# A change to a kernel

A Trainium2 kernel in Tile. Each change is traced through the code before it is run; then its result is given, and at the end why.

## The inputs

From the reference program:

~~~python
D_MODEL = 1024
BATCH = 1
SEQ = 2048
DEPTH = 1
EPS = 1e-6
N_HEADS_ATT = 8
N_KV_HEADS = 2
HEAD_DIM_ATT = 64
GROUP_SIZE = N_HEADS_ATT // N_KV_HEADS
WINDOW = 128
BLOCK = 128
N_HEADS_M = 4
HEAD_DIM_M = 128
CHUNK = 128
CONV_WIDTH = 3
ATT_Q = N_HEADS_ATT * HEAD_DIM_ATT
ATT_KV = N_KV_HEADS * HEAD_DIM_ATT
M_W = N_HEADS_M * HEAD_DIM_M
MIX_WIDTH = ATT_Q + M_W
N_GATES = 4 * N_HEADS_M
IN_SIZES = [ATT_Q, ATT_KV, ATT_KV, M_W, M_W, M_W, M_W, N_GATES]
IN_COLS = int(sum(IN_SIZES))
IN_SPLITS = [int(s) for s in np.cumsum(IN_SIZES)[:-1]]
D_FF = ((8 * D_MODEL // 3 + 255) // 256) * 256
N_MOD = 6
kernel_name = "hymba_style_attn_mlstm_encoder_layer"
_drawn_inputs = setup_inputs
def setup_inputs(seed: int = 0) -> dict:
    key = jax.random.key(seed)
    ks = jax.random.split(key, 20)
    nrm = lambda k, shape, scale: jax.random.normal(k, shape, jnp.float32) * scale
    gain = lambda k, shape: 1.0 + 0.02 * jax.random.normal(k, shape, jnp.float32)
    fb = jnp.linspace(3.0, 6.0, N_HEADS_M, dtype=jnp.float32)
    b_gates = jnp.concatenate([
        nrm(ks[8], (DEPTH, N_HEADS_M), 0.1),
        fb + nrm(ks[9], (DEPTH, N_HEADS_M), 0.1),
        nrm(ks[10], (DEPTH, N_HEADS_M), 0.1),
        fb + nrm(ks[11], (DEPTH, N_HEADS_M), 0.1),
    ], axis=-1)
    return {
        "x": nrm(ks[0], (BATCH, SEQ, D_MODEL), 1.0),
        "c": nrm(ks[1], (BATCH, D_MODEL), 1.0),
        "w_mod": nrm(ks[2], (DEPTH, D_MODEL, N_MOD * D_MODEL), D_MODEL ** -0.5),
        "b_mod": nrm(ks[3], (DEPTH, N_MOD * D_MODEL), 0.02),
        "g_norm1": gain(ks[4], (DEPTH, D_MODEL)),
        "w_in": nrm(ks[5], (DEPTH, D_MODEL, IN_COLS), D_MODEL ** -0.5),
        "conv_w": nrm(ks[6], (DEPTH, CONV_WIDTH, 2 * M_W), CONV_WIDTH ** -0.5),
        "conv_b": nrm(ks[7], (DEPTH, 2 * M_W), 0.02),
        "b_gates": b_gates,
        "sink": nrm(ks[12], (DEPTH, N_HEADS_ATT), 0.5),
        "g_attn_out": gain(ks[13], (DEPTH, ATT_Q)),
        "g_mlstm_out": gain(ks[14], (DEPTH, M_W)),
        "w_out": nrm(ks[15], (DEPTH, MIX_WIDTH, D_MODEL), MIX_WIDTH ** -0.5),
        "g_norm2": gain(ks[16], (DEPTH, D_MODEL)),
        "w_ffn_in": nrm(ks[17], (DEPTH, D_MODEL, 2 * D_FF), D_MODEL ** -0.5),
        "w_ffn_out": nrm(ks[18], (DEPTH, D_FF, D_MODEL), D_FF ** -0.5),
        "g_final": gain(ks[19], (D_MODEL,)),
    }
def setup_inputs(seed=0):
    import zlib
    import numpy as np
    out = dict(_drawn_inputs(seed))
    spreads = {}
    factors = {'g_norm1': 6.535,
     'conv_b': 200.0,
     'sink': 8.0,
     'g_attn_out': 63.798,
     'g_mlstm_out': 100.645,
     'g_norm2': 13.715,
     'g_final': 22.283}
    for name, (base, spread) in spreads.items():
        noise = np.random.default_rng([zlib.crc32(name.encode()), seed]).standard_normal(out[name].shape)
        drawn = base * np.exp(spread * noise) if base else spread * noise
        out[name] = __import__('jax').numpy.asarray(drawn.astype(out[name].dtype))
    for name, factor in factors.items():
        out[name] = (out[name] * factor).astype(out[name].dtype)
    return out
~~~

## The kernel

This version passes the check below. Parts that the changes do not touch are left out, as marked.

~~~python
import math
from collections import deque
from contextlib import ExitStack
from itertools import islice
import concourse.bass as bass
import concourse.tile as tile
from concourse import mybir
from concourse.masks import make_identity
from concourse._compat import with_exitstack
F32 = mybir.dt.float32
F32R = mybir.dt.float32r
BF16 = mybir.dt.bfloat16
I32 = mybir.dt.int32
AF = mybir.ActivationFunctionType
ALU = mybir.AluOpType
MUL, ADD, SUB, MAX, MIN = ALU.mult, ALU.add, ALU.subtract, ALU.max, ALU.min
PSUM = bass.MemoryType.PSUM
DRAM = bass.MemoryType.DRAM
P = 128
T = 2048
D = 1024
KT = D // P
NT = T // P
NB = T // 512
DFF = 2816
HA, KV, HD = 8, 2, 64
# ... lines 27 to 31 left out
def hybrid_layer_kernel(
    ctx: ExitStack, tc: tile.TileContext,
    x, c, w_mod, b_mod, g_norm1, w_in, conv_w, conv_b, b_gates, sink,
    g_attn_out, g_mlstm_out, w_out, g_norm2, w_ffn_in, w_ffn_out, g_final, out,
):
    nc = tc.nc
    pe, dve, act, pool, sp = nc.tensor, nc.vector, nc.scalar, nc.gpsimd, nc.sync
    x, out = x[0], out[0]
    w_mod, w_in, w_out = w_mod[0], w_in[0], w_out[0]
    w_ffn_in, w_ffn_out = w_ffn_in[0], w_ffn_out[0]
    cp = ctx.enter_context(tc.tile_pool(name="const", bufs=1))
    dp = ctx.enter_context(tc.tile_pool(name="dram", bufs=1, space=DRAM))
    pp = ctx.enter_context(tc.tile_pool(name="psum", bufs=2, space=PSUM))
    def bank(tag, name):
        return pp.tile([P, 512], F32, tag=tag, name=name, bufs={"g": 2, "a": 2, "b": 1, "c": 2, "d": 1}[tag])
    def mm3(o, lh, ll, rh, rl, first, last):
        pe.matmul(o, lh, rh, start=first, stop=False)
        pe.matmul(o, lh, rl, start=False, stop=False)
        pe.matmul(o, ll, rh, start=False, stop=last)
    vst_d = dp.tile([T, KV, 2, HD], F32, name="vst_d")
    vaug_d = dp.tile([T, HM, 129], F32, name="vaug_d")
    qk_d = dp.tile([2, HM, NB, P, 512], F32, name="qk_d")
    qst_d = dp.tile([HA, P, T], F32, name="qst_d")
    kst_d = dp.tile([KV, 2, P, T], F32, name="kst_d")
    mxa_d = dp.tile([NT, 512, P], F32, name="mxa_d")
    mxm_d = dp.tile([HM, NT, P, P], F32, name="mxm_d")
    og_d = dp.tile([NT, HM, P, P], F32, name="og_d")
    x1_d = dp.tile([T, D], F32, name="x1_d")
    st_d = dp.tile([2, P], F32, name="st_d")
# ... lines 61 to 66 stand in the diff
    dve.memset(ones_r.bitcast(F32), 1.0)
    ones = ones_r.bitcast(F32)
    cols = cp.tile([P, 112], F32, name="cols")
    sc_col = cp.tile([P, KT], F32, name="sc_col")
    mod = cp.tile([P, 6, KT], F32, name="mod")
    gs1 = cp.tile([P, KT], F32, name="gs1")
    gs2 = cp.tile([P, KT], F32, name="gs2")
    cvw = cp.tile([P, 3, KT], F32, name="cvw")
# ... lines 75 to 85 stand in the diff
        dve.tensor_scalar(hh, vv, -0.5, None, MUL)
        for _ in range(3):
            dve.tensor_tensor(a, y, y, MUL)
            dve.tensor_tensor(a, a, hh, MUL)
            dve.scalar_tensor_tensor(y, a, 1.5, y, ADD, MUL)
        return y
    fill = deque()
    def pull(n=1):
        while n > 0 and fill:
            if next(fill[0], None) is None:
                fill.popleft()
            else:
                n -= 1
    def finish_fill(g):
        while any(f is g for f in fill):
            pull()
    def split(src, hi, lo):
        act.activation(hi, src, AF.Copy)
        dve.tensor_tensor(lo, src, hi.bitcast(F32), SUB)
    xs, s2s = ExitStack(), ExitStack()
    hp = ctx.enter_context(tc.tile_pool(name="big", bufs=1, side="left"))
    def big(i, name, shape=(P, 2, 512), dt=F32R):
        return hp.tile(list(shape), dt, tag=f"big{i}", name=name)
    class Kt:
        def __init__(self, n, name):
            self.t = [[big(8 * n + 4 * z + i, name) for i in range(4)] for z in range(2)]
# ... lines 112 to 133 stand in the diff
    wm_slots = deque(range(8, 16))
    def load_mod(m, z):
        r = []
        for k in range(0, KT, 2):
            w = big(wm_slots[0], "wmod", (P, 2, 512), F32)
            wm_slots.rotate(-1)
            sp.dma_start(w, w_mod[k * P:(k + 2) * P, m * D + z * 512:m * D + (z + 1) * 512]
                         .rearrange("(k p) c -> p k c", p=P))
            r.append(w)
        return r
    def mod_sum(pl, m, z, ws_, n_pe):
        acc = pl.tile([P, 512], F32, tag="macc", name="macc")
        for k in range(n_pe, KT):
            w = ws_[k // 2][:, k % 2, :]
# ... lines 148 to 151 left out
        if n_pe:
            ps = bank("b", "modrow")
            for k in range(n_pe):
                pe.matmul(ps[:1, :], sc_col[:, k:k + 1], ws_[k // 2][:, k % 2, :], start=k == 0, stop=False)
            pe.matmul(ps[:1, :], ones[:, 0:1], acc, start=False, stop=True)
            row = pl.tile([1, 512], F32, tag="mrow", name="mrow", bufs=1)
            act.activation(row, ps[:1, :], AF.Copy)
            ps = bank("b", "modps")
            for k in range(4):
                pe.matmul(ps[:, k:k + 1], row[:, k * P:(k + 1) * P], ones[:1, 0:1], start=True, stop=True)
        else:
            ps = bank("d", "modps")
# ... lines 164 to 166 left out
    def mod_bias(m, z, ps):
        o = O_BM + m * KT + 4 * z
        dve.tensor_tensor(mod[:, m, 4 * z:4 * z + 4], ps[:, :4], cols[:, o:o + 4], ADD)
    wslots = deque()
    def load_w(src, shape, gate=None):
        pl, i = wslots[0]
        wslots.rotate(-1)
        r = pl.tile([P, D], F32, tag="wraw", name="wraw", bufs=1)
        hi = pl.tile([P, D], F32R, tag=f"w{i}h", name="whi", bufs=1)
        lo = pl.tile([P, D], F32R, tag=f"w{i}l", name="wlo", bufs=1)
        v = lambda t: t.rearrange("p (a b) -> p a b", a=shape[0])
        sp.dma_start(v(r), src)
        if gate is not None:
            pool.tensor_tensor(v(r), v(r), gate, MUL)
        act.activation(hi, r, AF.Copy)
        pool.tensor_tensor(lo, r, hi.bitcast(F32), SUB)
        return v(hi), v(lo)
# ... lines 184 to 193 stand in the diff
        rows = s1.tile([112, P], F32, name="rows", bufs=1)
        sp.dma_start(c8, c.rearrange("o (a b) -> (o a) b", b=P))
        wm = {(1, 0): load_mod(1, 0)}
        for src, o, n in ((c, O_C, 8), (g_norm1, O_G1, 8), (g_norm2, O_G2, 8), (conv_b, O_CB, 8),
                          (conv_w[0], O_CW, 24), (b_mod, O_BM, 48), (g_attn_out, O_GA, 4), (g_mlstm_out, O_GM, 4)):
            sp.dma_start(rows[o:o + n, :], src.rearrange("o (a b) -> (o a) b", b=P))
        ps = bank("a", "colps")
        pe.transpose(ps[:, :KT], c8, ident[:KT, :KT])
        cc8 = s1.tile([P, KT], F32, name="cc8", bufs=1)
        th = s1.tile([P, KT], F32, name="th", bufs=1)
        dve.tensor_copy(cc8, ps[:, :KT])
        act.activation(th, cc8, AF.Tanh, scale=0.5)
        dve.scalar_tensor_tensor(sc_col, th, 1.0, cc8, ADD, MUL)
        dve.tensor_scalar(sc_col, sc_col, 0.5, None, MUL)
        ps = bank("a", "colps")
        pe.transpose(ps[:, :112], rows, ident[:112, :112])
        dve.tensor_copy(cols, ps[:, :112])
        dve.tensor_scalar(cvw, cols[:, O_CW:O_CW + 24].rearrange("p (j k) -> p j k", j=3), 0.5, None, MUL)
        dve.tensor_scalar(cvb, cols[:, O_CB:O_CB + KT], 0.5, None, MUL)
# ... lines 213 to 218 left out
        bg = s1.tile([P, 16], F32, name="bg", bufs=1)
        sp.dma_start(bg, b_gates[0].partition_broadcast(P))
        def load_x(n):
            r = []
            for i in range(4):
                t = (big(20 + 4 * n + i, "xt", (P, D), F32) if n in (1, 2) else
                     s1.tile([P, D], F32, tag="x4", name="xt", bufs=4))
                sp.dma_start(t, x[(4 * n + i) * P:(4 * n + i + 1) * P, :])
                r.append(t)
            return r
        NA, NV = 272, 384
        wh = sw.tile([P, KT, NA + NV], F32R, name="wnh", bufs=1)
        wl = sw.tile([P, KT, NA + NV], F32R, name="wnl", bufs=1)
        BD = (slice(0, 4), slice(4, 8))
        def start_mod(z):
# ... lines 234 to 236 left out
            for m, n_pe in ((1, 0), (0, 4)):
                mod_sum(s1, m, z, wm[m, z], n_pe)
            dve.scalar_tensor_tensor(gs1[:, BD[z]], mod[:, 1, BD[z]], 1.0, cols[:, O_G1 + 4 * z:O_G1 + 4 * z + 4], ADD, MUL)
        def load_nat(z):
            w4 = w_in[z * 512:(z + 1) * 512].rearrange("(k p) c -> p k c", p=P)
            r = [big(16 + 4 * z, "wnr", (P, 4, 144), F32)] + [big(17 + 4 * z + i, "wnr", (P, 2, 512), F32) for i in range(2)]
# ... lines 243 to 247 left out
        def split_nat(z, r):
            ks = BD[z]
            act.activation(wh[:, ks, :144], r[0], AF.Copy)
            dve.tensor_tensor(wl[:, ks, :144], r[0], wh[:, ks, :144].bitcast(F32), SUB)
            for i in range(4):
                k, v = 4 * z + i, r[1 + i // 2][:, i % 2]
                act.activation(wh[:, k, 144:], v, AF.Copy)
                (pool, dve)[i % 2].tensor_tensor(wl[:, k, 144:], v, wh[:, k, 144:].bitcast(F32), SUB)
        def norm1(n, xt):
            hT.append(Kt(n, f"hT{n}"))
            return norm_block(s1, xt, gs1, mod[:, 0, :], hT[n])
        def nat_mm(n, i, pa, pv, ks):
            for o, cs in ((pa[:, :NA], slice(0, NA)), (pv[:, :NV], slice(NA, NA + NV))):
                for k in ks:
                    lh, ll = (hT[n](s, k, slice(i * P, (i + 1) * P)) for s in (0, 1))
                    mm3(o, lh, ll, wh[:, k, cs], wl[:, k, cs], k == 0, k == KT - 1)
        gn = cp.tile([P, 2, 2, HM, NT], F32, name="gn")
        bgv = bg.rearrange("p (d y h) -> p y d h", d=2, y=2)
        xts = [load_x(0)]
        start_mod(0)
# ... lines 268 to 274 stand in the diff
        start_mod(1)
        split_nat(1, wn[1])
        deque(g0, 0)
        xts += [load_x(1), load_x(2)]
        for n in range(NB):
            if n + 1 < NB:
                deque(norm1(n + 1, xts[n + 1] if n < 2 else load_x(3)), 0)
            else:
                xs.close()
                wp = ctx.enter_context(tc.tile_pool(name="w", bufs=1, side="left", reuse_waits="tile"))
                wslots.extend([(wp, 0), (wp, 1)])
                w_first = proj_cols(C_KM)
            for i in range(4):
                tt = 4 * n + i
                if n == 0 and i < 3:
                    pa, pv = ops[i]
                    nat_mm(n, i, pa, pv, range(4, KT))
                else:
                    pa, pv = bank("g", "pa"), bank("a", "pv")
                    nat_mm(n, i, pa, pv, range(KT))
                vs = sw.tile([P, KV, 2, HD], F32R, tag="vs", name="vs", bufs=1)
                va = sw.tile([P, HM, 129], F32, tag="va", name="va")
                pav = pa[:, :128].rearrange("p (k d) -> p k d", k=KV)
                act.activation(vs[:, :, 0, :], pav, AF.Copy)
                dve.tensor_tensor(vs[:, :, 1, :], pav, vs[:, :, 0, :].bitcast(F32), SUB)
                dve.tensor_tensor(gn[:, :, :, :, tt], pa[:, 128:144].rearrange("p (d y h) -> p y d h", d=2, y=2), bgv, ADD)
                act.activation(va[:, 0, :128], pa[:, 144:272], AF.Copy)
                act.activation(va[:, 1:, :128], pv[:, :384].rearrange("p (h d) -> p h d", d=128), AF.Copy)
                pool.memset(va[:, :, 128:129], 1.0)
# ... lines 304 to 309 stand in the diff
                pe.matmul(ps, w[i == 2][:, k, :], hT[n](i == 1, k), start=(k == 0 and i == 0),
                          stop=(k == KT - 1 and i == 2))
                yield True
    def conv_tile(j, h, w=None):
        w = w or proj_cols((C_QM, C_KM)[j] + h * P)
        kk = j * HM + h
        w0, w1, w2 = (cvw[:, i, kk:kk + 1] for i in range(3))
        edge = s2.tile([P, 2 * NB], F32, tag="edge", name="edge")
        prev = None
        def finish(a, n):
            t = s2.tile([P, 512], F32, tag="ctanh", name="ctanh")
            act.activation(t, a, AF.Tanh)
            dve.scalar_tensor_tensor(a, t, 1.0, a, ADD, MUL)
            sp.dma_start(qk_d[j, h, n], a)
        for n in range(NB):
            ps = bank("g", "gps")
            yield from proj_mm(ps, w, n)
            a = s2.tile([P, 512], F32, tag="cacc", name="cacc", bufs=3)
            act.activation(a, ps, AF.Identity, bias=cvb[:, kk:kk + 1], scale=w1)
            act.activation(edge[:, 2 * n:2 * n + 2], ps[:, 0:512:511], AF.Copy)
            dve.scalar_tensor_tensor(a[:, 1:], ps[:, :511], w0, a[:, 1:], MUL, ADD)
            dve.scalar_tensor_tensor(a[:, :511], ps[:, 1:], w2, a[:, :511], MUL, ADD)
            if prev is not None:
                dve.scalar_tensor_tensor(a[:, 0:1], edge[:, 2 * n - 1:2 * n], w0, a[:, 0:1], MUL, ADD)
                dve.scalar_tensor_tensor(prev[:, 511:512], edge[:, 2 * n:2 * n + 1], w2, prev[:, 511:512], MUL, ADD)
                finish(prev, n - 1)
            prev = a
        finish(prev, NB - 1)
    def qk_att(pl, tags, j):
        w = proj_cols(C_QA + j * P)
        for n in range(NB):
            ps = bank("g", "gps")
            yield from proj_mm(ps, w, n)
            ts = slice(n * 512, (n + 1) * 512)
            hi = pl.tile([P, 512], F32R, tag=tags[0][0], name="qhi", bufs=tags[0][1])
            lo = pl.tile([P, 512], F32R, tag=tags[1][0], name="qlo", bufs=tags[1][1])
            s = 0.125 if j < 4 else 1.0
            act.activation(hi, ps, AF.Copy, scale=s)
            dve.scalar_tensor_tensor(lo, ps, s, hi.bitcast(F32), MUL, SUB)
            for i in range(2):
                rs = slice(i * 64, (i + 1) * 64)
                if j < 4:
                    sp.dma_start(qst_d[2 * j + i, 0:64, ts], hi[rs].bitcast(F32))
                    sp.dma_start(qst_d[2 * j + i, 64:128, ts], lo[rs].bitcast(F32))
                else:
                    for z in range(2):
                        sp.dma_start(kst_d[i, 0, z * 64:(z + 1) * 64, ts], hi[rs].bitcast(F32))
                        sp.dma_start(kst_d[i, 1, z * 64:(z + 1) * 64, ts], lo[rs].bitcast(F32))
    def o_tiles(heads, blocks, ws_):
        if not ws_:
            ws_.extend(proj_cols(C_OM + h * P) for h in heads)
        for n in blocks:
            for h, w in zip(heads, ws_):
                ps = bank("g", "gps")
                yield from proj_mm(ps, w, n)
                t = wp.tile([P, 512], F32, tag="oth", name="oth")
                act.activation(t, ps, AF.Tanh, scale=0.5)
# ... lines 367 to 373 left out
    def mod_steps(m):
        for z in range(2):
            acc = s2.tile([P, 512], F32, tag="macc", name="macc", bufs=1)
            for k in range(KT):
                w = s2.tile([P, 512], F32, tag="wmod", name="wmod")
                sp.dma_start(w, w_mod[k * P:(k + 1) * P, m * D + z * 512:m * D + (z + 1) * 512])
# ... lines 380 to 383 left out
                if k < KT - 1:
                    yield True
            hi = s2.tile([P, 512], F32R, tag="macch", name="macch", bufs=1)
            lo = s2.tile([P, 512], F32R, tag="maccl", name="maccl", bufs=1)
            split(acc, hi, lo)
            later.append([4, lambda z=z, hi=hi, lo=lo: mod_row(m, z, hi, lo)])
            yield True
    def mod_row(m, z, hi, lo):
        ps = bank("a", "modrow")
        pe.matmul(ps, ones_r, hi, start=True, stop=False)
        pe.matmul(ps, ones_r, lo, start=False, stop=True)
        row = s2.tile([P, 512], F32, tag="macch", name="mrow", bufs=1)
        act.activation(row, ps, AF.Copy)
        for k in range(4):
            rk = row[:, k * P:(k + 1) * P]
            dve.tensor_tensor_reduce(out=rk, in0=rk, in1=ident, op0=MUL, op1=ADD, scale=1.0, scalar=0.0,
                                     accum_out=mod[:, m, 4 * z + k:4 * z + k + 1])
        if z:
            o = O_BM + m * KT
            dve.tensor_tensor(mod[:, m, :], mod[:, m, :], cols[:, o:o + KT], ADD)
    def mlstm(h, mods, nb, nf):
        DS = float(128 ** -0.5)
        row = lambda d, cc: d * 64 + h * NT + cc
        cb = s2.tile([P, NT, 129], F32, tag="cb", name="cb", bufs=1)
        eTv = eT.rearrange("p (d r) -> p d r", d=2)
        def load_v(n):
            va = s2.tile([P, 4, 129], F32, tag="mv", name="mv", bufs=2)
# ... lines 411 to 436 left out
        for cc in list(range(NT - 1, 0, -1)) + [0]:
# ... lines 438 to 441 left out
            new = None
            if cc:
                new = (cc, *k_chunk(blk[n][0][:, i * P:(i + 1) * P], blk[n][1][:, i, :], 1, cc))
# ... lines 445 to 482 left out
        def products(cc, sc, qs, va_c, kv, cf):
# ... lines 484 to 503 left out
            hst, ssq = out_[n]
# ... lines 505 to 512 left out
            jk = s2.tile([P, P], BF16, tag="mjk", name="mjk", bufs=1)
# ... lines 514 to 526 left out
        for cc in range(NT + 1):
            tick()
            next(mods, None)
            new = None
            if cc < NT:
                new = scores(cc)
# ... lines 533 to 536 left out
    def att_loads(bi, kv):
        k0, k1 = max(0, bi - 1), min(NT - 1, bi + 1)
        nk = k1 - k0 + 1
        ks = slice(k0 * P, (k1 + 1) * P)
# ... lines 541 to 547 left out
    class Unit:
# ... lines 549 to 573 left out
        def transpose(self, i):
            if i >= self.nk:
                return
            tp = bank("ccb"[i], "atp")
            for g in range(4):
                pe.transpose(tp[:, g * P:(g + 1) * P], self.p[g][:, i * P:(i + 1) * P], ident)
            hi = s3.tile([P, 512], F32R, tag="apth", name="apth", bufs=3)
            lo = s3.tile([P, 512], F32R, tag="aptl", name="aptl", bufs=3)
            split(tp, hi, lo)
            self.pt.append((hi, lo))
        def values(self, i):
# ... lines 585 to 588 left out
            hi, lo = self.pt[i]
# ... lines 590 to 592 left out
                t = s3.tile([64, 512], F32, tag="at", name="at")
# ... lines 594 to 597 left out
    ps = bank("c", "gps")
# ... lines 599 to 602 left out
    dve.memset(s2.tile([P, 512], F32, tag="ctanh", name="gt3")[:, 0:1], 0.0)
# ... lines 604 to 608 left out
    ig, fg = gt("ig"), gt("fg")
# ... lines 610 to 659 left out
    act.activation(it, ux, AF.Exp, bias=mc[:, 0:1], scale=-1.0)
    dve.tensor_scalar(it, it, float(128 ** -0.5), None, MUL)
    dve.tensor_tensor(em, b, ux, ADD)
    act.activation(em, em, AF.Exp, scale=-1.0)
    act.activation(wr, r, AF.Exp, bias=mc[:, 1:2])
# ... lines 665 to 668 left out
    def gates_end():
        ps = bank("c", "gps2")
        for j, s in enumerate((r, wr, em)):
            pe.transpose(ps[:, j * P:(j + 1) * P], s, ident)
        for j, o in enumerate((rT, wT, eT)):
# ... lines 674 to 677 left out
    for h in range(HM):
        fill.extend(convs[h])
# ... lines 680 to 682 left out
    first = [qk_att(s2, tags2, j) for j in (4, 0, 1)]
    fill.extend(first)
# ... lines 685 to 689 left out
    for _ in range(6):
# ... lines 691 to 694 left out
    assert not fill and not later
    dve.scalar_tensor_tensor(gs2, mod[:, 4, :], 1.0, cols[:, O_G2:O_G2 + KT], ADD, MUL)
    sp.dma_start(gate_d[0].rearrange("(k p) -> p k", p=P), mod[:, 2, :])
    sp.dma_start(gate_d[1].rearrange("(k p) -> p k", p=P), mod[:, 5, :])
    s2s.close()
    s3s, mxs = ExitStack(), ExitStack()
    s3 = s3s.enter_context(tc.tile_pool(name="s3", bufs=2, side="right", reuse_waits="tile"))
    bias = s3.tile([P, HA, 3 * P], BF16, name="abias", bufs=1)
    skb = s3.tile([P, HA], F32, name="skb", bufs=1)
    nsk = s3.tile([P, HA], F32, name="nsk", bufs=1)
    sp.dma_start(skb, sink[0].partition_broadcast(P))
# ... lines 706 to 712 left out
    for h in range(HA):
        dve.tensor_scalar(bias[:, h, :], d2, -(2.0 ** -(h + 1)), None, MUL)
    tags3 = (("qhi", 2), ("qlo", 2))
    second = [qk_att(s3, tags3, j) for j in (2, 3)]
    fill.extend(second)
    BO = tuple(reversed(range(NB)))
    TO = [4 * n + i for n in BO for i in range(4)]
    wo23 = []
    lasts = [o_tiles((2, 3), (n,), wo23) for n in BO]
    fill.extend([o_tiles((h,), range(NB), []) for h in (0, 1)] + lasts)
    order = [(bi, kv) for kv in range(KV) for bi in range(NT)]
    ahead = att_loads(*order[0])
    pull(44)
    u1 = u2 = None
    for s_ in range(len(order) + 2):
        if s_ + 1 == NT:
# ... lines 729 to 731 left out
        if s_ < len(order):
            u0 = Unit(*ahead)
            if s_ + 1 < len(order):
                ahead = att_loads(*order[s_ + 1])
        for g in range(4):
# ... lines 737 to 739 left out
            if u2 and g < 3:
                u2.values(g)
# ... lines 742 to 747 left out
            pull(2 if i < 2 else 1)
        u2, u1 = u1, u0
    s3s.close()
    xp = ctx.enter_context(tc.tile_pool(name="xp", bufs=2, side="left", reuse_waits="tile"))
    mx = mxs.enter_context(tc.tile_pool(name="mx", bufs=2, side="right", reuse_waits="tile"))
    def mix_load(tt):
        raw = mx.tile([P, KT, P], F32, tag="mraw", name="mraw")
        sp.dma_start(raw[:, 0:4, :], mxa_d[tt].rearrange("(k p) t -> p k t", p=P))
        sp.dma_start(raw[:, 4:8, :], mxm_d[:, tt].rearrange("h p t -> p h t"))
        og = mx.tile([P, 4, P], F32, tag="og", name="og", bufs=1)
        sp.dma_start(og, og_d[tt].rearrange("h p t -> p h t"))
        xr = mx.tile([P, D], F32, tag="xr", name="xr")
# ... lines 760 to 772 stand in the diff
        mh = mx.tile([P, KT, P], F32R, tag="mh", name="mh")
        ml = mx.tile([P, KT, P], F32R, tag="ml", name="ml")
        for ks in (slice(4, 8), slice(0, 4)):
            act.activation(mh[:, ks, :], raw[:, ks, :], AF.Copy)
# ... lines 777 to 784 stand in the diff
        wo.append(Kt(3 - j, f"wo{j}"))
        for k in range(0, KT, 2):
            r = xp.tile([P, 2, 512], F32, tag="xt", name="wor", bufs=4)
            sp.dma_start(r, w_out[k * P:(k + 2) * P, js].rearrange("(k p) c -> p k c", p=P))
            hi, lo = (wo[j].t[z][k // 2] for z in range(2))
            pool.tensor_tensor(r, r, g1b[:, js].unsqueeze(1).to_broadcast([P, 2, 512]), MUL)
# ... lines 791 to 796 stand in the diff
    mixes.append(mix_load(TO[1]))
    w_out_half(0)
    finish_fill(lasts[1])
# ... lines 800 to 816 stand in the diff
            po = bank("g", "ops")
            for k in range(KT):
                mm3(po, mh[:, k, :], ml[:, k, :], wo[j](0, k), wo[j](1, k), k == 0, k == KT - 1)
                yield True
            dve.tensor_tensor(xr[:, js], xr[:, js], po, ADD)
        sp.dma_start(x1_d[tt * P:(tt + 1) * P, :], xr)
    norms = deque()
# ... lines 824 to 831 stand in the diff
                nxt = mix_scale(*mixes.popleft())
            if i == 2 and tt + 2 < NT:
                mixes.append(mix_load(TO[tt + 2]))
            if norms and i % 4 == 1 and next(norms[0], None) is None:
                norms.popleft()
        while fill:
            pull()
# ... lines 839 to 928 stand in the diff
def kernel(**inputs):
    import numpy as _np
    import concourse.bacc as _bacc
    import concourse.tile as _tile
    from concourse import mybir as _mybir
    from concourse.bass_utils import run_bass_kernel_spmd as _run
    nc = _bacc.Bacc("TRN2", target_bir_lowering=False, num_devices=1, dynamic_dma_scratch_size=1024)
    arrays, args = {}, []
    for name in _INS:
        a = _np.ascontiguousarray(inputs[name])
        arrays[f"in_{name}_dram"] = a
        args.append(nc.dram_tensor(f"in_{name}_dram", a.shape, _mybir.dt.from_np(a.dtype), kind="ExternalInput").ap())
    for i, (shape, dtype) in enumerate(_OUTS):
        dt = _mybir.dt.from_np(_np.dtype(dtype))
        args.append(nc.dram_tensor(f"out_{i}_dram", shape, dt, kind="ExternalOutput").ap())
# ... lines 944 to 948 left out
~~~

## The check

Each version is built for the chip and then run in the instruction-level simulator with its race detector on. The run must end, and the outputs must be finite and agree with the reference within bounds. A version can fail by a data race, a semaphore race, a deadlock, NaN or inf, wrong values, a read of memory that it has not written, or a refusal by the build. The simulator fills memory that was never written with NaN and refuses most reads of bytes that still belong to an earlier tile. Tile gives a tile its slot at its first write; tiles of one tag take their slots in the order in which the code first writes them, while other ready work may be reordered; a deadlock over slots is found when the kernel is built.

## Change 1, to the kernel above

~~~diff
--- before.py
+++ after.py
@@ -61,6 +61,8 @@
     rw_d = dp.tile([3, P], F32, name="rw_d")
     bc_d = dp.tile([HM, NT, 4, P], F32, name="bc_d")
     gate_d = dp.tile([2, D], F32, name="gate_d")
+    hop_d = dp.tile([2, 7, 4, P, 512], F32, name="hop_d")
+    a_d = dp.tile([2, DFF // P, P, T // 2], F32, name="a_d")
     ident = cp.tile([P, P], F32, name="ident")
     make_identity(nc, ident)
     ones_r = cp.tile([P, P], F32R, name="ones_r")
@@ -75,11 +77,9 @@
     cvb = cp.tile([P, KT], F32, name="cvb")
     gml = cp.tile([P, HM], F32, name="gml")
     O_C, O_G1, O_G2, O_CB, O_CW, O_BM, O_GA, O_GM = 0, 8, 16, 24, 32, 56, 104, 108
-    def rsqrt(pl, v, n, d, tag):
-        vv = pl.tile([P, n], F32, tag=tag + "v", name=tag + "v")
-        hh = pl.tile([P, n], F32, tag=tag + "h", name=tag + "h")
-        yi = pl.tile([P, n], I32, tag=tag + "y", name=tag + "y")
-        a = pl.tile([P, n], F32, tag=tag + "a", name=tag + "a")
+    def rsqrt(pl, v, n, d, tag, bufs=2):
+        vv, hh, yi, a = (pl.tile([P, n], dt, tag=tag + i, name=tag + i, bufs=bufs)
+                         for i, dt in (("v", F32), ("h", F32), ("y", I32), ("a", F32)))
         y = yi.bitcast(F32)
         dve.tensor_scalar(vv, v, 1.0 / d, EPS, MUL, ADD)
         dve.tensor_scalar(yi, vv.bitcast(I32), -0.5, 1597463007.0, MUL, ADD)
@@ -112,22 +112,24 @@
         def __call__(self, z, k, sl=slice(None)):
             return self.t[z][k // 2][:, k % 2, sl]
     hT = []
-    def norm_block(pl, xt, gs, shift, dst, tags="bd"):
+    def normalised(pl, xt):
         ssq = pl.tile([P, 4], F32, tag="ssq", name="ssq")
         for i in range(4):
-            jk = pl.tile([P, D], BF16, tag="ntmp", name="junk", bufs=2)
+            jk = pl.tile([P, D], BF16, tag="junk", name="junk", bufs=1)
             act.activation(jk, xt[i], AF.Square, accum_out=ssq[:, i:i + 1])
         r = rsqrt(pl, ssq, 4, D, "rs")
         for i in range(4):
             dve.tensor_scalar(xt[i], xt[i], r[:, i:i + 1], None, MUL)
-        for _ in range(4):
-            yield True
+    def turned(t, xt, k, tag, gs, shift):
+        ps = bank(tag, "trn")
+        for i in range(4):
+            pe.transpose(ps[:, i * P:(i + 1) * P], xt[i][:, k * P:(k + 1) * P], ident)
+        act.activation(t, ps, AF.Identity, bias=shift[:, k:k + 1], scale=gs[:, k:k + 1])
+    def norm_block(pl, xt, gs, shift, dst):
+        normalised(pl, xt)
         for k in range(KT):
-            ps = bank(tags[k % 2], "trn")
-            for i in range(4):
-                pe.transpose(ps[:, i * P:(i + 1) * P], xt[i][:, k * P:(k + 1) * P], ident)
             t = pl.tile([P, 512], F32, tag="ntmp", name="ntmp", bufs=2)
-            act.activation(t, ps, AF.Identity, bias=shift[:, k:k + 1], scale=gs[:, k:k + 1])
+            turned(t, xt, k, "bd"[k % 2], gs, shift)
             dve.tensor_copy(dst(0, k), t)
             dve.tensor_tensor(dst(1, k), t, dst(0, k).bitcast(F32), SUB)
             yield True
@@ -184,10 +186,6 @@
     def proj_cols(c0):
         return load_w(w_in[:, c0:c0 + P].rearrange("(k p) c -> p k c", p=P), (KT, P))
     maskb = cp.tile([P, 2, P], F32, name="maskb")
-    rT = cp.tile([P, P], F32, name="rT")
-    wT = cp.tile([P, P], F32, name="wT")
-    eT = cp.tile([P, P], F32, name="eT")
-    dec = cp.tile([P, P], F32, name="dec")
     s1 = xs.enter_context(tc.tile_pool(name="sx", bufs=2, side="left", reuse_waits="tile"))
     with tc.tile_pool(name="sw", bufs=2, side="right", reuse_waits="tile") as sw:
         c8 = s1.tile([8, P], F32, name="c8", bufs=1)
@@ -268,7 +266,7 @@
         wn = [load_nat(z) for z in range(2)]
         split_nat(0, wn[0])
         g0 = norm1(0, xts[0])
-        deque(islice(g0, 8), 0)
+        deque(islice(g0, 4), 0)
         ops = {i: (bank("gga"[i], "pa"), bank("acc"[i], "pv")) for i in range(3)}
         for i in range(3):
             nat_mm(0, i, *ops[i], range(4))
@@ -304,6 +302,7 @@
                 sp.dma_start(vst_d[tt * P:(tt + 1) * P], vs.bitcast(F32))
                 sp.dma_start(vaug_d[tt * P:(tt + 1) * P], va)
     s2 = s2s.enter_context(tc.tile_pool(name="s2", bufs=2, side="right", reuse_waits="tile"))
+    rT, wT, eT, dec = (s2.tile([P, P], F32, name=n, bufs=1) for n in ("rT", "wT", "eT", "dec"))
     def proj_mm(ps, w, n):
         for k in range(KT):
             for i in range(3):
@@ -760,13 +759,13 @@
         sp.dma_start(xr, x[tt * P:(tt + 1) * P, :])
         sq = mx.tile([P, 4, P], F32, tag="msq", name="msq", bufs=1)
         act.activation(sq, raw[:, 0:4, :], AF.Square)
-        ss = mx.tile([P, P], F32, tag="mss", name="mss")
+        ss = mx.tile([P, P], F32, tag="mss", name="mss", bufs=1)
         dve.tensor_reduce(ss, sq.rearrange("p k t -> p t k"), axis=mybir.AxisListType.X, op=ADD)
         return tt, raw, og, xr, ss
     def mix_scale(tt, raw, og, xr, ss):
         ps = bank("b", "aps")
         pe.matmul(ps[:, :P], ones, ss, start=True, stop=True)
-        r = rsqrt(mx, ps[:, :P], P, 512, "ar")
+        r = rsqrt(mx, ps[:, :P], P, 512, "ar", 1)
         dve.scalar_tensor_tensor(raw[:, 4:8, :], og, 1.0, raw[:, 4:8, :], ADD, MUL)
         for k in range(4):
             dve.scalar_tensor_tensor(raw[:, k, :], raw[:, k, :], cols[:, O_GA + k:O_GA + k + 1], r, MUL, MUL)
@@ -777,8 +776,6 @@
         for e, ks in ((pool, slice(4, 8)), (dve, slice(0, 4))):
             e.tensor_tensor(ml[:, ks, :], raw[:, ks, :], mh[:, ks, :].bitcast(F32), SUB)
         return tt, xr, mh, ml
-    g1b = mx.tile([P, D], F32, name="g1b", bufs=1)
-    sp.dma_start(g1b, gate_d[0].partition_broadcast(P))
     wo = []
     def w_out_half(j):
         js = slice(j * 512, (j + 1) * 512)
@@ -791,6 +788,8 @@
             act.activation(hi, r, AF.Copy)
             dve.tensor_tensor(lo, r, hi.bitcast(F32), SUB)
     finish_fill(lasts[0])
+    g1b = wp.tile([P, D], F32, tag="wraw", name="g1b", bufs=1)
+    sp.dma_start(g1b, gate_d[0].partition_broadcast(P))
     mixes = deque([mix_load(TO[0])])
     pull(24)
     nxt = mix_scale(*mixes.popleft())
@@ -800,17 +799,50 @@
     w_out_half(1)
     while fill:
         pull()
-    hf = [None, None]
-    def load_x1(n):
-        r = []
+    OPS = ("B11", "B21", "T2", "T3", "T1", "T4", "B22")
+    def norm2(hh, z, tags):
+        n = BO[2 * hh + z]
+        xt = [xp.tile([P, D], F32, tag="xt", name="x1t", bufs=4) for _ in range(4)]
         for i in range(4):
-            t = xp.tile([P, D], F32, tag="xt", name="x1t", bufs=4)
-            sp.dma_start(t, x1_d[(4 * n + i) * P:(4 * n + i + 1) * P, :])
-            r.append(t)
-        return r
-    def norm2(n, slot, tags="bd"):
-        hf[slot] = Kt(1 - slot, f"hf{slot}")
-        return norm_block(xp, load_x1(n), gs2, mod[:, 3, :], hf[slot], tags)
+            sp.dma_start(xt[i], x1_d[(4 * n + i) * P:(4 * n + i + 1) * P, :])
+        normalised(xp, xt)
+        op = {o: hop_d[hh, i] for i, o in enumerate(OPS)}
+        new = lambda: xp.tile([P, 512], F32, tag="n2", name="n2", bufs=5)
+        for _ in range(4):
+            yield True
+        if z == 0:
+            for k in range(KT):
+                t = new()
+                turned(t, xt, k, tags[k % 2], gs2, mod[:, 3, :])
+                sp.dma_start(op["B11" if k < 4 else "B21"][k % 4], t)
+                yield True
+        else:
+            for k in range(4):
+                b11, b21, b12, b22, t3 = (new() for _ in range(5))
+                sp.dma_start(b11, op["B11"][k])
+                sp.dma_start(b21, op["B21"][k])
+                turned(b12, xt, k, tags[0], gs2, mod[:, 3, :])
+                yield True
+                turned(b22, xt, k + 4, tags[1], gs2, mod[:, 3, :])
+                sp.dma_start(op["B22"][k], b22)
+                dve.tensor_tensor(t3, b22, b12, SUB)
+                sp.dma_start(op["T3"][k], t3)
+                dve.tensor_tensor(b12, b12, b11, SUB)
+                sp.dma_start(op["T1"][k], b12)
+                dve.tensor_tensor(b11, b22, b12, SUB)
+                sp.dma_start(op["T2"][k], b11)
+                dve.tensor_tensor(b21, b11, b21, SUB)
+                sp.dma_start(op["T4"][k], b21)
+                yield True
+    def load_ops(hh, us):
+        for u in us:
+            hl = [[big(4 * u + 2 * z + i, OPS[u]) for i in range(2)] for z in range(2)]
+            for i in range(2):
+                hi, lo = hl[0][i], hl[1][i]
+                sp.dma_start(lo.bitcast(F32), hop_d[hh, u, 2 * i:2 * i + 2].rearrange("k p t -> p k t"))
+                act.activation(hi, lo.bitcast(F32), AF.Copy)
+                dve.tensor_tensor(lo, lo.bitcast(F32), hi.bitcast(F32), SUB)
+            yield hl
     def out_proj(tt, xr, mh, ml):
         for j in range(2):
             js = slice(j * 512, (j + 1) * 512)
@@ -824,8 +856,7 @@
     for tt in range(NT):
         fill.append(out_proj(*nxt))
         if tt in (5, 9):
-            n = (tt - 5) // 4
-            norms.append(norm2(BO[n], n, "cd"))
+            norms.append(norm2(0, (tt - 5) // 4, "cd"))
         for i in range(16):
             pull(1)
             if i == 0 and mixes:
@@ -839,90 +870,164 @@
     while norms:
         for _ in norms.popleft():
             pass
+    hop = list(load_ops(0, range(7)))
     hand.close()
     mxs.close()
-    with tc.tile_pool(name="ff", bufs=2, side="right", reuse_waits="tile") as ff:
-        g2b = ff.tile([P, D], F32, name="g2b", bufs=1)
-        gfb = ff.tile([P, D], F32, name="gfb", bufs=1)
-        sp.dma_start(g2b, gate_d[1].partition_broadcast(P))
-        sp.dma_start(gfb, g_final.partition_broadcast(P))
+    with tc.tile_pool(name="ff", bufs=1, side="right", reuse_waits="tile") as ff:
         NJ = DFF // P
-        wslots.extend([(ff, 2), (ff, 3)])
-        def act_pair(j):
-            wg, wu = (load_w(w_ffn_in[:, o + j * P:o + (j + 1) * P].rearrange("(k p) c -> p k c", p=P),
-                             (KT, P)) for o in (0, DFF))
-            q = j % 5
-            ah, al = (big(16 + 4 * z + q, "a" + "hl"[z]) if q < 4 else
-                      ff.tile([P, 2, 512], F32R, tag="a" + "hl"[z], name="a" + "hl"[z], bufs=1) for z in range(2))
-            tmp = []
-            for n in range(2):
-                ps = bank("g", "fg")
-                for k in range(KT):
-                    mm3(ps, wg[0][:, k, :], wg[1][:, k, :], hf[n](0, k), hf[n](1, k), k == 0, k == KT - 1)
-                t = ff.tile([P, 512], F32, tag="ft", name="ft", bufs=3)
-                act.activation(t, ps, AF.Tanh, scale=0.5)
-                dve.scalar_tensor_tensor(t, t, 1.0, ps, ADD, MUL)
-                tmp.append(t)
-            for n in range(2):
-                ps = bank("a", "fu")
-                for k in range(KT):
-                    mm3(ps, wu[0][:, k, :], wu[1][:, k, :], hf[n](0, k), hf[n](1, k), k == 0, k == KT - 1)
-                t = tmp[n]
-                dve.scalar_tensor_tensor(t, t, 0.5, ps, MUL, MUL)
-                split(t, ah[:, n, :], al[:, n, :])
+        ring = deque([(hp, f"big{i}") for i in range(28, 32)] + [(wp, f"w{i}{z}") for i in range(2) for z in "hl"]
+                     + [(ff, f"r{i}") for i in range(4)])
+        def ring_tile(name, shape=(P, 2, 512)):
+            pl, tag = ring[0]
+            ring.rotate(-1)
+            return pl.tile(list(shape), F32R, tag=tag, name=name, bufs=1)
+        def ot(name, shape=(P, 512), dt=F32):
+            return ff.tile(list(shape), dt, tag="ot", name=name, bufs=8)
+        def weights(j):
+            v = lambda t: t.rearrange("p (k c) -> p k c", c=P)
+            w11, w12, s2_, s3_, s1_, w22, s4_ = (ring_tile(n) for n in ("A11", "A12", "S2", "S3", "S1", "A22", "S4"))
+            g = wp.tile([P, D], F32, tag="wraw", name="graw", bufs=1)
+            a21 = wp.tile([P, 512], F32, tag="oth", name="A21", bufs=1)
+            a22 = ff.tile([P, 512], F32, tag="tm", name="A22r", bufs=1)
+            cg, cu = (slice(o + j * P, o + (j + 1) * P) for o in (0, DFF))
+            sp.dma_start(v(g), w_ffn_in[:, cg].rearrange("(k p) c -> p k c", p=P))
+            sp.dma_start(v(a21), w_ffn_in[0:512, cu].rearrange("(k p) c -> p k c", p=P))
+            sp.dma_start(v(a22), w_ffn_in[512:1024, cu].rearrange("(k p) c -> p k c", p=P))
+            a11, a12 = g[:, :512], g[:, 512:]
+            def part(t, f, e):
+                act.activation(t[:, 0, :], f, AF.Copy)
+                e.tensor_tensor(t[:, 1, :], f, t[:, 0, :].bitcast(F32), SUB)
+            def comb(f, g, op):
+                t = ff.tile([P, 512], F32, tag="sf", name="sf", bufs=2)
+                pool.tensor_tensor(t, f, g, op)
+                return t
+            f1 = comb(a21, a22, ADD)
+            f2 = comb(f1, a11, SUB)
+            part(w11, a11, dve)
+            part(s1_, f1, dve)
+            part(w12, a12, dve)
+            f3 = comb(a11, a21, SUB)
+            part(s2_, f2, dve)
+            f4 = comb(a12, f2, SUB)
+            part(s3_, f3, dve)
+            part(w22, a22, pool)
+            part(s4_, f4, dve)
+            return w11, w12, s2_, s3_, s1_, w22, s4_
+        banks = deque("gaca")
+        def pair(hh, j, ws_, hop):
+            def prod(u):
+                ps = bank(banks[0], "fp")
+                banks.rotate(-1)
+                w, (hi, lo) = ws_[u], hop[u]
+                for k in range(4):
+                    ks = slice(k * P, (k + 1) * P)
+                    mm3(ps, w[:, 0, ks], w[:, 1, ks], hi[k // 2][:, k % 2, :], lo[k // 2][:, k % 2, :], k == 0, k == 3)
+                return ps
+            s1_, g0, t0, u2, u3, up1, t1 = (ot(n) for n in ("s1", "g0", "t0", "u2", "u3", "up1", "t1"))
+            act.activation(s1_, prod(0), AF.Copy)
+            dve.tensor_tensor(g0, prod(1), s1_, ADD)
+            act.activation(t0, g0, AF.Tanh, scale=0.5)
+            dve.scalar_tensor_tensor(g0, t0, 1.0, g0, ADD, MUL)
+            dve.tensor_tensor(u2, prod(2), s1_, ADD)
+            dve.tensor_tensor(u3, prod(3), u2, ADD)
+            p5 = prod(4)
+            dve.tensor_tensor(up1, p5, u3, ADD)
+            dve.tensor_tensor(u2, p5, u2, ADD)
+            dve.tensor_tensor(u3, u3, prod(5), SUB)
+            pool.tensor_tensor(u3, u3, g0, MUL)
+            sp.dma_start(a_d[hh, j, :, 0:512], u3)
+            dve.tensor_tensor(u2, prod(6), u2, ADD)
+            act.activation(t1, u2, AF.Tanh, scale=0.5)
+            dve.scalar_tensor_tensor(u2, t1, 1.0, u2, ADD, MUL)
+            pool.tensor_tensor(up1, up1, u2, MUL)
+            sp.dma_start(a_d[hh, j, :, 512:1024], up1)
+        nxt_w = weights(0)
+        norms = deque([norm2(1, 0, "bd"), norm2(1, 1, "bd")])
+        for hh in range(2):
+            for j in range(NJ):
+                ws_ = nxt_w
+                if hh == 0 or j + 1 < NJ:
+                    nxt_w = weights((j + 1) % NJ)
+                pair(hh, j, ws_, hop)
+                for _ in range(2):
+                    if hh == 0 and j > 0 and norms and next(norms[0], None) is None:
+                        norms.popleft()
+            if hh == 0:
+                assert not norms
+                hop = list(load_ops(1, range(7)))
+        g2h = wp.tile([P, D], F32, tag="wraw", name="g2h", bufs=1)
+        sp.dma_start(g2h, gate_d[1].partition_broadcast(P))
+        dve.tensor_scalar(g2h, g2h, 0.5, None, MUL)
+        gfb = [ff.tile([P, 512], F32, tag="sf", name="gfb", bufs=2) for _ in range(2)]
+        for m in range(2):
+            sp.dma_start(gfb[m], g_final[m * 512:(m + 1) * 512].partition_broadcast(P))
+        w2 = []
+        def half_tile(m, name):
+            return (wp, ff)[m].tile([P, 512], F32, tag=("oth", "tm")[m], name=name, bufs=1)
+        def load_w2(k):
+            def new(i, name):
+                s_ = 2 * k + i - 4
+                if s_ < 0:
+                    return xp.tile([P, D], F32R, tag="xt", name=name, bufs=4)
+                return big(s_, name, (P, D)) if s_ < 28 else ring_tile(name, (P, D))
+            hi, lo = new(0, "w2h"), new(1, "w2l")
+            for m in range(2):
+                ms = slice(m * 512, (m + 1) * 512)
+                r = half_tile(m, "w2r")
+                sp.dma_start(r, w_ffn_out[k * P:(k + 1) * P, ms])
+                act.activation(hi[:, ms], r, AF.Copy)
+                dve.tensor_tensor(lo[:, ms], r, hi[:, ms].bitcast(F32), SUB)
+            w2.append((hi, lo))
+        def load_a(t0, nt, k):
+            hh, o = divmod(t0 * P, T // 2)
+            ah, al = (ot(n, (P, nt * P), F32R) for n in ("ah", "al"))
+            sp.dma_start(al.bitcast(F32), a_d[hh, k, :, o:o + nt * P])
+            act.activation(ah, al.bitcast(F32), AF.Copy)
+            dve.tensor_tensor(al, al.bitcast(F32), ah.bitcast(F32), SUB)
             return ah, al
-        def finish(hh, fa):
-            for i in range(8):
-                tt = TO[hh * 8 + i]
-                z = fa[i]
-                ssq = xp.tile([P, 1], F32, tag="fssq", name="fssq")
-                jk = xp.tile([P, D], BF16, tag="ntmp", name="junk", bufs=2)
-                act.activation(jk, z, AF.Square, accum_out=ssq)
-                r = rsqrt(xp, ssq, 1, D, "fr")
-                dve.scalar_tensor_tensor(z, z, r[:, 0:1], gfb, MUL, MUL)
-                sp.dma_start(out[tt * P:(tt + 1) * P, :], z)
-        NG = NJ // 4 * 4
-        old = None
-        for hh in range(2):
-            for j0 in range(0, NG, 4):
-                ac = [act_pair(j) for j in range(j0, j0 + 4)]
-                if j0 == 0:
-                    if old is not None:
-                        finish(0, old)
-                    fa = []
-                    for i in range(8):
-                        z = big(24 + i, "fa", (P, D), F32)
-                        sp.dma_start(z, x1_d[TO[hh * 8 + i] * P:(TO[hh * 8 + i] + 1) * P, :])
-                        fa.append(z)
-                for m in range(4):
-                    ms = slice(m * 256, (m + 1) * 256)
-                    w2 = load_w(w_ffn_out[j0 * P:(j0 + 4) * P, ms].rearrange("(k p) c -> p k c", p=P), (4, 256),
-                                g2b[:, ms].unsqueeze(1).to_broadcast([P, 4, 256]))
-                    for i in range(8):
-                        ps = bank("c", "fo")
-                        n, o = divmod(i, 4)
-                        os_ = slice(o * P, (o + 1) * P)
-                        for k in range(4):
-                            mm3(ps[:, :256], ac[k][0][:, n, os_], ac[k][1][:, n, os_], w2[0][:, k, :], w2[1][:, k, :],
-                                k == 0, k == 3)
-                        dve.tensor_tensor(fa[i][:, ms], fa[i][:, ms], ps[:, :256], ADD)
-            ac = [act_pair(j) for j in range(NG, NJ)]
-            if hh == 0:
-                for n in range(2):
-                    deque(norm2(BO[2 + n], n), 0)
-            w2 = [load_w(w_ffn_out[j * P:(j + 1) * P, :].rearrange("p (a c) -> p a c", a=2), (2, 512),
-                         g2b.rearrange("p (a c) -> p a c", a=2)) for j in range(NG, NJ)]
-            for i in range(8):
-                n, o = divmod(i, 4)
-                os_ = slice(o * P, (o + 1) * P)
+        eight = deque("gagacbcd")
+        t0 = 0
+        for nt in (3, 3, 2, 3, 3, 2):
+            last = t0 + nt == NT
+            KL = 3 if last else 0
+            ps = []
+            for _ in range(2 * nt):
+                ps.append(bank(eight[0], "fo"))
+                eight.rotate(-1)
+            def mms(i, k, a):
+                os_ = slice(i * P, (i + 1) * P)
                 for m in range(2):
-                    ps = bank("c", "fo")
-                    for k in range(NJ - NG):
-                        mm3(ps, ac[k][0][:, n, os_], ac[k][1][:, n, os_], w2[k][0][:, m, :], w2[k][1][:, m, :],
-                            k == 0, k == NJ - NG - 1)
-                    dve.tensor_tensor(fa[i][:, m * 512:(m + 1) * 512], fa[i][:, m * 512:(m + 1) * 512], ps, ADD)
-            old = fa
-        finish(1, old)
+                    ms = slice(m * 512, (m + 1) * 512)
+                    mm3(ps[2 * i + m], a[0][:, os_], a[1][:, os_], w2[k][0][:, ms], w2[k][1][:, ms], k == 0, k == NJ - 1)
+            for k in range(NJ - KL):
+                if t0 == 0:
+                    load_w2(k)
+                a = load_a(t0, nt, k)
+                for i in range(nt):
+                    mms(i, k, a)
+            tail = [load_a(t0, nt, k) for k in range(NJ - KL, NJ)]
+            for i in range(nt):
+                for k, a in enumerate(tail):
+                    mms(i, NJ - KL + k, a)
+                tt = TO[t0 + i]
+                ts = slice(tt * P, (tt + 1) * P)
+                ssq = xp.tile([P, 2], F32, tag="fssq", name="fssq")
+                z = []
+                for m in range(2):
+                    ms = slice(m * 512, (m + 1) * 512)
+                    xh = xp.tile([P, 512], F32, tag="n2", name="xh", bufs=5)
+                    sp.dma_start(xh, x1_d[ts, ms])
+                    tm = half_tile(m, "tm")
+                    dve.tensor_tensor(tm, ps[2 * i + m], g2h[:, ms], MUL)
+                    (dve if last else pool).tensor_tensor(xh, xh, tm, ADD)
+                    act.activation(tm, xh, AF.Square, accum_out=ssq[:, m:m + 1])
+                    z.append(xh)
+                dve.tensor_tensor(ssq[:, 0:1], ssq[:, 0:1], ssq[:, 1:2], ADD)
+                r = rsqrt(xp, ssq[:, 0:1], 1, D, "fr")
+                for m in range(2):
+                    dve.scalar_tensor_tensor(z[m], z[m], r[:, 0:1], gfb[m], MUL, MUL)
+                    sp.dma_start(out[ts, m * 512:(m + 1) * 512], z[m])
+            t0 += nt
 _INS = ['x', 'c', 'w_mod', 'b_mod', 'g_norm1', 'w_in', 'conv_w', 'conv_b', 'b_gates', 'sink',
         'g_attn_out', 'g_mlstm_out', 'w_out', 'g_norm2', 'w_ffn_in', 'w_ffn_out', 'g_final']
 _OUTS = [((1, 2048, 1024), 'float32')]
~~~

### Trace

1. Hunks in order.
- DRAM `hop_d [2,7,4,P,512]` and `a_d [2,22,P,1024]` are added.
- `rsqrt` gains `bufs`. The norm splits into `normalised`/`turned`; `junk` gets its own tag (1 buffer), and four leading yields go.
- `rT,wT,eT,dec` move from `cp` to `s2`.
- `islice(g0, 8)` becomes 4.
- `mss` and the `ar*` tags drop to one buffer; `g1b` moves to `wp` tag `wraw`.
- `norm2` writes seven operands through tag `n2` (5 buffers); `load_ops` fills big0..27.
- The FFN becomes seven products per pair, using a 12-slot ring, `sf`, `ot`, `tm` and `oth`.
- The output product keeps all of `w_ffn_out` in SBUF and uses eight banks.

2. Algebra. With rows gate/up and columns z=0/z=1: S1=A21+A22 (`f1`), S2=S1-A11 (`f2`), S3=A11-A21 (`f3`), S4=A12-S2 (`f4`). On the other side T1=B12-B11 (into `b12`), T2=B22-T1 (into `b11`), T3=B22-B12 (taken before `b12` is changed), T4=T2-B21. `OPS` pairs A11·B11, A12·B21, S2·T2, S3·T3, S1·T1, A22·T4, S4·B22.
`g0`=P0+P1 is gate z0. `u2`=P0+S2T2, `u3`=u2+S3T3, `up1`=u3+S1T1 is up z1. `u3 - prod(5)` is up z0, and u2+S1T1+S4B22 is gate z1. All four blocks are right. (tanh+1)·g is twice silu, and `g2h` carries 0.5.

3. First norm. The old generator gave 4 empty yields, then one per k; 8 steps reached k=3. Now 4 steps reach k=3, before `start_mod(1)`. The k≥4 part still follows it. Consistent.

4. Is each norm2 input stored? By tt=5, the `while fill` loop at the end of tt=3 has traced the final store of out_proj(3), so block BO[0] is in `x1_d`. At tt=9 the same holds for TO[4..7]. Each norm2 has 12 yields: 4 steps per tt finish the first by tt=8. `hop_d[0]` is written before `load_ops(0)`, which follows the draining of `norms`. For hh=1, 26 steps are needed and j=1..21 gives 42, so `assert not norms` holds.

5. `n2`, five buffers: trip k first-writes b11, b21, b12, b22, t3, all five; every reader of trip k is traced before trip k+1. `xt`: four per norm2, released before the next call. Closed by those counts.

6. `g1b` in `wraw`: does a later `load_w` want the slot? `wo23` is filled by `lasts[0]`, which `finish_fill(lasts[0])` completes; later `o_tiles` find `ws_` non-empty. The heads 0 and 1 generators stand earlier in `fill`. Closed.

7. big tags: wo0 is 24..31, wo1 16..23. Ops take 0..27 after every out_proj is traced; the ring takes 28..31. Reads of hT end with the drained fill.

8. Ring. Seven tiles per `weights`, 12 slots. weights(1) uses positions 7..11, then A22 at 0 and S4 at 1, which hold A11 and A12 of j=0. These wait for prod(0) and prod(1) of pair 0, traced afterwards. Do those matmuls need anything behind the waiting writes? They need weights(0), hop, and banks whose readers are older. PE can proceed while ACT's slot write waits, so no cycle arises. A middle trip is alike: with seven products rotating over `gaca`, a product waits only for the second-previous user of its tag.

9. `sf`, two buffers: f1 and f2 are live, and f3 takes f1's slot after `part(s1_, f1)`. f4 = a12 - f2 is written while f2 is read. Would f4 wait for f2, hence for itself? f3's slot is the one that comes free, by `part(s3_, f3, dve)`. That call is traced after f4, but it runs on ACT and DVE, needs only f3 and its ring slot, and can go ahead of the blocked Pool op. Slots come from a free pool, so f4 takes f3's. This holds unless slots rotate strictly.

10. `ot`: seven tiles per pair against eight; with `load_a`, two per k and six in the tail. Fits. `graw`, A21 and A22r have one buffer each, and all their readers are traced before the next weights call.

11. Space. Before, in the mx phase: cp about 6, big 128, wp 22, xp about 20.6, mx 45 (with g1b 4, mss 1, ar 4). After: cp -2 KiB; xp +8 KiB (n2 10240 + junk 2048 - old ntmp 4096 = 8192 B); mx -6.5 KiB (4096+512+2048 = 6656 B). Net 8192-6656-2048 = -512 B. In the ff phase the right side is r0..3 16384 + tm 2048 + sf 4096 + ot 16384 = 38912 B, less than the new mx side of about 38.5 KiB (39424 B). The sx phase is +2048 for junk, -2048 from cp. The s2 phase is equal. The overall peak does not grow.

12. Moved rT..dec carry explicit names and one buffer. If the default tag follows the name, four slots result, as with the other named tiles. Their printed writers and readers sit in the gates and mLSTM code, before `s2s.close()`; part of that code is left out.

13. Single `mss` and `ar*`: mix_scale pops at i==0 and the next mix_load comes at i==2, so one `ss` is outstanding.

14. w2: indices -4..-1 go to `xt` (4), 0..27 to big, 28..39 are 12 ring tiles, each slot once. `a_d` offsets for t0=0,3,6,8,11,14 are 0,384,768,0,384,768 with widths 384,384,256; none crosses a half. Feature order and `TO` match.

15. Banks. `gagacbcd` has g2 a2 c2 b1 d1. Groups take 6,6,4 banks, 16 in all, twice round. Each accumulator owns a whole bank, so `start` at k=0 clears no other group's bits, since has_written is cleared per 2 KiB bank, as the Trainium skill's PSUM page states. Group 2 starts on the free c and d and then waits for group 1's earlier-traced evacuations. The last group's KL=3 tail uses w2[19..21], with stop at 21.

16. Legality. Pool operands are all SBUF (`u3`, `g0`, `up1`, `xh`, `tm`, `f*`). Each DVE op has at most one PSUM input. DMA touches no PSUM. Raw fp32 lands in `lo.bitcast(F32)` and `al.bitcast(F32)` only from the kernel's own DRAM tiles `hop_d` and `a_d`, and is rewritten as float32r before any matmul.

17. Weighing. No fault follows from the printed lines. The riskiest access is f4's slot in `sf`, closed by `part(s3_, f3, dve)` freeing f3; next is the ring overlap, closed by pair(j)'s prod(0) and prod(1) needing only older work. Rounding growth from the seven-product scheme stays small with hi/lo splits. The forecast is a pass, with a slot deadlock as the residual risk.

Verdict before the run: it passes the check (chance of passing: 82 in 100).

### Result

The version passed the check.

## Why change 1 passed

A near version deadlocked:

~~~text
DeadlockException: Deadlock detected!
Tile wraw_10207 (needed by I-10210, InstDMACopy from kernel.py::180) is waiting for a slot of tag 'wraw' (without tag= or offset=, a tile's tag is its name) of pool 'w' (bufs=1); all of that tag's slots are held by g1b_10202.
Tile mss_10354 (needed by I-10355, InstTensorReduce from kernel.py::763) is waiting for a slot of tag 'mss' (without tag= or offset=, a tile's tag is its name) of pool 'mx' (bufs=1); all of that tag's slots are held by mss_10286.
Tile wo0_10356 (needed by I-10367, InstActivation from kernel.py::790) is waiting for a slot of tag 'big24' of pool 'big' (bufs=1); all of that tag's slots are held by hT3_1115.
[cut]
~~~

From that version to this one (the hunks that bear on the fault; 5 others are left out):

~~~diff
--- before.py
+++ after.py
@@ -777,6 +777,4 @@
             e.tensor_tensor(ml[:, ks, :], raw[:, ks, :], mh[:, ks, :].bitcast(F32), SUB)
         return tt, xr, mh, ml
-    g1b = wp.tile([P, D], F32, tag="wraw", name="g1b", bufs=1)
-    sp.dma_start(g1b, gate_d[0].partition_broadcast(P))
     wo = []
     def w_out_half(j):
@@ -791,4 +789,6 @@
             dve.tensor_tensor(lo, r, hi.bitcast(F32), SUB)
     finish_fill(lasts[0])
+    g1b = wp.tile([P, D], F32, tag="wraw", name="g1b", bufs=1)
+    sp.dma_start(g1b, gate_d[0].partition_broadcast(P))
     mixes = deque([mix_load(TO[0])])
     pull(24)
~~~

The tightest spot is tag `wraw` of pool `w`, with one buffer, which `load_w` and `g1b` share. `g1b` is read by `pool.tensor_tensor(r, r, g1b[:, js]...)` in `w_out_half(0)` and `w_out_half(1)`, so the slot stays taken until both are done. The first of those calls writes `wo0` into big24 to big31, which `hT3` holds until the last `o_tiles` matmuls on block 3 have run.

In the near version `g1b` was written before `finish_fill(lasts[0])`, where `proj_cols` still had raw weights to load. The message shows the ring: `wraw_10207` waits for `g1b_10202`, and `wo0_10356` waits for `hT3_1115`. The projections needed that load, `hT3` needed the projections, and `g1b` could be freed only past `wo0`. The wait of `mss_10354` on `mss_10286` is likely a consequence: its matmul reader stands behind the stuck projections.

Here `finish_fill(lasts[0])` comes first. It traces what is left of the single-head generator of head 1 and all of the one that fills `wo23`. Later `o_tiles` find `ws_` non-empty and call `load_w` no more, and every block 3 projection is already traced. The next `wraw` tile, `graw`, comes after the last reader of `g1b`. The rule, that a tile takes its slot at its first write and that tiles of one tag take their slots in the code order of their first writes, is the stated Tile rule; the message confirms that `g1b` held the slot.

On a chip. No chip run of this version is shown, and a pass in the simulator leaves that open.

The trace in hindsight. The forecast was right. Step 6 decided it: it asked whether a later `load_w` needs the slot of `g1b` and closed that with `finish_fill(lasts[0])` and the non-empty `ws_`, the very order that the near version broke. Step 17 ranked the slot of `f4` above this one, although the near run shows `wraw` to be the place that locks. Step 12 rested partly on left-out lines. Step 9 left open "unless slots rotate strictly"; the pass shows that `sf` with two buffers builds in this order. The build likewise bears out step 8's ring overlap and step 11's conclusion that the tiles fit, though not its byte figures one by one.

To carry over. When a long-lived tile is moved into a one-buffer tag that a lazily run loader also uses, check that every remaining load of that tag is traced before the tile's first write, or that no use of the tile waits for slots or work that depend on a load traced after it.
